# A change to a kernel

A Trainium2 kernel in Tile for eight cores. Each change is traced through the code before it is run; then its result is given, and at the end why.

## The inputs

From the reference program:

~~~python
D_MODEL = 1024
BATCH = 1
SEQ = 2048
DEPTH = 1
EPS = 1e-6
CONV_WIDTH = 4
MIX_WIDTH = 2 * D_MODEL
ATT_HEAD_DIM = 64
ATT_WIDTH = MIX_WIDTH // 4
ATT_HEADS = ATT_WIDTH // ATT_HEAD_DIM
Q_BLOCK = 128
SSD_HEAD_DIM = 64
SSD_WIDTH = MIX_WIDTH // 2
SSD_HEADS = SSD_WIDTH // SSD_HEAD_DIM
SSD_GROUPS = 2
SSD_STATE = 128
SSD_CHUNK = 128
SSD_CONV_DIM = SSD_WIDTH + 2 * SSD_GROUPS * SSD_STATE
DT_MIN = 0.001
DT_MAX = 0.1
LRU_WIDTH = MIX_WIDTH // 4
LRU_BLOCKS = 8
LRU_BLOCK_DIM = LRU_WIDTH // LRU_BLOCKS
LRU_C = 8.0
IN_SIZES = (ATT_WIDTH, ATT_WIDTH, ATT_WIDTH, ATT_WIDTH, ATT_HEADS,
            SSD_WIDTH, SSD_CONV_DIM, SSD_HEADS,
            LRU_WIDTH, LRU_WIDTH)
D_IN = sum(IN_SIZES)
kernel_name = 'hymba_fox_ssd_rglru_hybrid'
~~~

The reference program's inputs, by name, type and shape, before any split over the cores:

~~~text
x: bfloat16 [1, 2048, 1024]
norm_g: bfloat16 [1, 1024]
w_in: bfloat16 [1, 1024, 5656]
q_norm_g: bfloat16 [1, 64]
k_norm_g: bfloat16 [1, 64]
forget_b: bfloat16 [1, 8]
ssd_conv_w: bfloat16 [1, 4, 1536]
ssd_conv_b: bfloat16 [1, 1536]
ssd_dt_bias: bfloat16 [1, 16]
ssd_a_log: bfloat16 [1, 16]
ssd_d: bfloat16 [1, 16]
ssd_norm_g: bfloat16 [1, 1024]
lru_conv_w: bfloat16 [1, 4, 512]
lru_conv_b: bfloat16 [1, 512]
lru_w_a: bfloat16 [1, 8, 64, 64]
lru_b_a: bfloat16 [1, 512]
lru_w_x: bfloat16 [1, 8, 64, 64]
lru_b_x: bfloat16 [1, 512]
lru_lambda: bfloat16 [1, 512]
w_out: bfloat16 [1, 2048, 1024]
~~~

## The kernel

This version passes the check below. Parts that the changes do not touch are left out, as marked.

~~~python
# ... lines 1 to 6 stand in the diff
BF = mybir.dt.bfloat16
F32 = mybir.dt.float32
GROUPS = [list(range(8))]
NEG = -30000.0
C_Q, C_K, C_V, C_ZA, C_F = 0, 512, 1024, 1536, 2048
C_ZS, C_XS, C_BC, C_DT, C_XL, C_ZL = 2056, 3080, 4104, 4616, 4632, 5144
def input_shard_spec():
    s = ("core_a", "core_b", "hbm")
    return {
        "forget_b": (None, s),
# ... lines 17 to 27 left out
def kernel(tc, ins, outs):
    nc = tc.nc
    out = outs[0][0]
    from contextlib import ExitStack
    with ExitStack() as es:
        sb = es.enter_context(tc.sbuf_pool(name="sb", bufs=1))
        wk = es.enter_context(tc.sbuf_pool(name="wk", bufs=2))
        psG = es.enter_context(tc.psum_pool(name="psG", bufs=4))
        psS = es.enter_context(tc.psum_pool(name="psS", bufs=3))
        psV = es.enter_context(tc.psum_pool(name="psV", bufs=1))
        def gps(dt=F32):
            return psG.tile([128, 512 if dt == F32 else 1024], dt, name="g")
        def bcast(ap, shape):
            return ap.to_broadcast(shape)
# ... lines 42 to 44 left out
        def act(out, in_, func, **kw):
            i = nc.scalar.activation(out=out, in_=in_, func=func, **kw)
            if func in (AF.Exp, AF.Ln, AF.Silu, AF.Tanh):
                if phase["gate"] is not None:
                    tc.add_manual_dep(i.ins, phase["gate"].ins.name, nosync, reason="table phase")
                phase["ops"].append(i)
            return i
        def table_gate(func):
            g = nc.scalar.preload_act_table_set(func)
            for o in phase["ops"]:
                tc.add_manual_dep(g.ins, o.ins.name, nosync, reason="table phase")
            phase["gate"], phase["ops"] = g, []
        table_gate("natural_log_exp_and_others")
        pid = nc.sync.partition_id()
        x_sb = sb.tile([128, 2, 1024], BF, name="x_sb")
        for t in range(2):
            for ph in range(2):
                nc.sync.dma_start(
# ... lines 63 to 74 stand in the diff
        def col(ap):
            return ap[:, :].rearrange("o c -> c o")
        cwT = ins["ssd_conv_w"][0].rearrange("k c -> c k")
# ... lines 78 to 85 stand in the diff
        WV = load_w("WV", [(C_V, 64), (C_F, 1), (C_DT, 2)], 67)
        b3 = small("b3", 3)
        dma(out=b3[:, 0:1], in_=ins["forget_b"][:, :].to_broadcast([128, 1]))
        dma(out=b3[:, 1:3], in_=ins["ssd_dt_bias"][:, :].to_broadcast([128, 2]))
        al = small("al", 2)
        dma(out=al[:], in_=ins["ssd_a_log"][:, :].to_broadcast([128, 2]))
        lam = small("lam", 1)
        dma(out=lam[64:128, :], in_=col(ins["lru_lambda"]))
        W2 = load_w("W2", [(C_BC, 64), (C_XL, 64)], 128)
        cw2 = small("cw2", 5)
        dma(out=cw2[0:64, 0:4], in_=cwT[bass.ds(pid * 64 + 1024, 64), :])
        dma(out=cw2[0:64, 4:5], in_=cbT[bass.ds(pid * 64 + 1024, 64), :])
        dma(out=cw2[64:128, 0:4], in_=ins["lru_conv_w"][0].rearrange("k c -> c k"))
        dma(out=cw2[64:128, 4:5], in_=col(ins["lru_conv_b"]))
        Wg = small("Wg", 128)
        dma(out=Wg[64:128, 0:64], in_=ins["lru_w_x"][0, 0])
        dma(out=Wg[64:128, 64:128], in_=ins["lru_w_a"][0, 0])
        bg = small("bg", 1)
        dma(out=bg[0:64, :], in_=col(ins["lru_b_x"]))
        dma(out=bg[64:128, :], in_=col(ins["lru_b_a"]))
        W1 = load_w("W1", [(C_XS, 128)], 128)
# ... lines 107 to 114 stand in the diff
        ng = small("ng", 8)
        dma(out=ng[:], in_=ins["ssd_norm_g"][0].rearrange("(r p) -> p r", p=128))
        def tri(name, keep, fill, base_val, mult, step, op):
            t = sb.tile([128, 128], BF, name=name)
            nc.gpsimd.memset(t[:], keep)
            nc.gpsimd.affine_select(out=t[:], in_=t[:], compare_op=op, fill=fill, base=base_val,
                                    pattern=[[step, 128]], channel_multiplier=mult)
            return t
        ident = tri("ident", 1.0, 0.0, 0, 1, -1, ALU.is_equal)
        qa = sb.tile([128, 2048], BF, name="qa")
        ka = sb.tile([128, 2048], BF, name="ka")
# ... lines 126 to 133 stand in the diff
        onesf = sb.tile([128, 16], F32, name="onesf")
        fp = sb.tile([128, 2, 16], F32, name="fp")
        vm = nc.vector.memset
# ... lines 137 to 154 stand in the diff
        ss = sb.tile([128, 2], F32, name="ss")
        rs = sb.tile([128, 2], F32, name="rs")
        xps = []
        for t in range(2):
            junk = wk.tile([128, 1024], BF, name="junk", tag="w2a")
            nc.scalar.activation(out=junk[:], in_=x_sb[:, t, :], func=AF.Square, accum_out=ss[:, t:t + 1])
            act(rs[:, t:t + 1], ss[:, t:t + 1], AF.Ln, scale=1.0 / 1024, bias=1e-6)
# ... lines 162 to 171 stand in the diff
                if ph == 0:
                    nc.vector.tensor_copy(out=xp[:], in_=src)
                else:
                    nc.scalar.copy(out=xp[:], in_=src)
                xps.append(xp)
        uu = [sb.tile([128, 8, 8, 64], BF, name=f"uT{p}", tag="U", bufs=4) for p in range(4)]
        with tc.collective(replica_groups=GROUPS, shared_outs=[t[:] for t in uu], sems=4) as cc:
            incs = [cc.remote_dma_broadcast_einops(uu[p][:], xps[p][:], remote_sem=cc.sems[p],
                                                   repeat="R p k i -> S p k R i") for p in range(4)]
            for p in range(4):
# ... lines 182 to 195 stand in the diff
        maskT = tri("maskT", 0.0, NEG, 0, -1, 1, ALU.is_ge)
        qkgs = sb.tile([128, 1], F32, name="qkgs")
        pts = nc.gpsimd.tensor_scalar
        def pmul(o, i, c):
            pts(out=o, in0=i, scalar1=c, scalar2=1.0, op0=ALU.mult, op1=ALU.mult)
        pmul(qkgs[0:64, :], qkg[0:64, :], 0.125)
# ... lines 202 to 210 stand in the diff
        bgh = sb.tile([128, 1], F32, name="bgh")
        aexp = sb.tile([128, 2], F32, name="aexp")
        diagD = sb.tile([128, 128], BF, name="diagD")
        dskf = sb.tile([128, 1], F32, name="dskf")
        def late_params():
            act(t_ab[R, 0:1], lam[R, :], AF.Abs)
            act(t_ab[R, 1:2], t_ab[R, 0:1], AF.Exp, scale=-1.0)
            act(t_ab[R, 2:3], t_ab[R, 1:2], AF.Ln, bias=1.0)
            act(aexp[:], al[:], AF.Exp)
            pts(out=t_ab[R, 3:4], in0=lam[R, :], scalar1=-1.0, scalar2=0.0, op0=ALU.mult, op1=ALU.max)
            nc.gpsimd.tensor_tensor(out=t_ab[R, 3:4], in0=t_ab[R, 3:4], in1=t_ab[R, 2:3], op=ALU.add)
            pmul(sp4[R, 0:1], t_ab[R, 3:4], 4.0)
            pmul(sp4[R, 1:2], t_ab[R, 3:4], -4.0)
            pmul(aexp[:], aexp[:], -1.0)
        def later_params():
            pmul(bgh[:], bg[:], 0.5)
            pmul(dskf[:], dsk[:], 1.0)
            pts(out=diagD[:], in0=ident[:], scalar1=dskf[:], scalar2=1.0, op0=ALU.mult, op1=ALU.mult)
# ... lines 229 to 233 left out
        def proj(W, b):
            ps = gps()
            for k in range(8):
                nc.tensor.matmul(ps[:], lhsT=W[:, k, :], rhs=uT[b][:, k, :], start=(k == 0), stop=(k == 7))
            return ps
        def conv(W, raw, cf, b, dst):
            ps = proj(W, b)
            c0 = 4 + b * 512
            nc.scalar.copy(out=raw[:, c0:c0 + 512], in_=ps[:])
            acc = wk.tile([128, 512], F32, name="acc", tag="w2a")
            nc.scalar.activation(out=acc[:], in_=ps[:], func=AF.Identity, scale=cf[:, 3:4], bias=cf[:, 4:5])
            p1 = wk.tile([128, 512], F32, name="p1", tag="w2c", bufs=1)
            pts(out=p1[:], in0=raw[:, c0 - 1:c0 + 511], scalar1=cf[:, 2:3], scalar2=1.0, op0=ALU.mult, op1=ALU.mult)
            nc.gpsimd.tensor_tensor(out=acc[:], in0=acc[:], in1=p1[:], op=ALU.add)
            for j in (2, 3):
                nc.vector.scalar_tensor_tensor(out=(dst if j == 3 else acc[:]), in0=raw[:, c0 - j:c0 - j + 512],
                                         scalar=cf[:, 3 - j:4 - j], in1=acc[:], op0=ALU.mult, op1=ALU.add)
        def conv2(b):
            conv(W2, raw2, cf2, b, post[b // 2][:, (b % 2) * 512:(b % 2 + 1) * 512])
        def conv1(b):
            conv(W1, raw1, cf1, b, xsS[:, b * 512:(b + 1) * 512])
        def qk_proj(b):
            ps = proj(W0, b)
            bs = slice(b * 512, (b + 1) * 512)
            sq = wk.tile([128, 512], BF, name="sq", tag="w1b")
            nc.scalar.activation(out=sq[:], in_=ps[:], func=AF.Square)
            p2 = gps()
            nc.tensor.matmul(p2[:], lhsT=blk[:], rhs=sq[:], start=True, stop=True)
            rq = wk.tile([128, 512], F32, name="rq", tag="w2b")
            act(rq[:], p2[:], AF.Ln, bias=1e-6)
            act(rq[:], rq[:], AF.Exp, scale=-0.5)
            nc.vector.scalar_tensor_tensor(out=qa[0:64, bs], in0=ps[0:64, :], scalar=qkgs[0:64, :], in1=rq[0:64, :],
                                           op0=ALU.mult, op1=ALU.mult)
            nc.vector.scalar_tensor_tensor(out=ka[0:64, bs], in0=ps[R, :], scalar=qkgs[R, :], in1=rq[R, :],
                                           op0=ALU.mult, op1=ALU.mult)
        def v_proj(b):
            ps = gps()
            pv = ps[:, 0:268].rearrange("p (t c) -> p t c", t=4)
            for t in range(4):
# ... lines 273 to 293 stand in the diff
        act(e3[:], e3[:], AF.Exp, scale=-1.0)
        act(e3[:], e3[:], AF.Ln, bias=1.0)
        sp3 = sb.tile([128, 16, 3], F32, name="sp3")
        nc.vector.scalar_tensor_tensor(out=sp3[:], in0=z3[:], scalar=0.0, in1=e3[:], op0=ALU.max, op1=ALU.add)
        adt = sb.tile([128, 16, 2], BF, name="adt")
        nc.vector.tensor_tensor(out=adt[:], in0=sp3[:, :, 1:3], in1=aexp[:].unsqueeze(1).to_broadcast([128, 16, 2]),
                                op=ALU.mult)
        adf = adt[:].rearrange("p c h -> p (c h)")
        adx = sb.tile([128, 16, 2, 64], BF, name="adx")
        nc.gpsimd.tensor_copy(out=adx[:], in_=adt[:].unsqueeze(3).to_broadcast([128, 16, 2, 64]))
        for b in range(2, 4):
            conv2(b)
            conv1(b)
        segs = []
        for b in range(4):
            seg = sb.tile([128, 4, 2, 128], BF, name="seg", tag="seg", bufs=2)
            nc.gpsimd.tensor_tensor(out=seg[:].rearrange("p c h s -> p (c h) s"),
                                    in0=tri_gt[:].unsqueeze(1).to_broadcast([128, 8, 128]),
                                    in1=adf[:, b * 8:(b + 1) * 8].unsqueeze(2).to_broadcast([128, 8, 128]),
                                    op=ALU.mult)
            segs.append(seg)
        def split(dst_hi, dst_lo, src, tmp):
            nc.vector.tensor_copy(out=dst_hi, in_=src)
            nc.vector.tensor_tensor(out=tmp, in0=src, in1=dst_hi, op=ALU.subtract)
            nc.vector.tensor_copy(out=dst_lo, in_=tmp)
        nc.vector.tensor_copy(out=fp[:, 0, :], in_=sp3[:, :, 0])
        nc.vector.tensor_tensor_scan(out=fp[:, 1, 1:16], data0=onesf[:, 0:15], data1=fp[:, 0, 0:15], initial=0.0,
                                     op0=ALU.mult, op1=ALU.add)
        fh = sb.tile([128, 2, 16], BF, name="fh")
        fl = sb.tile([128, 2, 16], BF, name="fl")
        ft = sb.tile([128, 2, 16], F32, name="ft")
        split(fh[:], fl[:], fp[:], ft[:])
        pc = gps()
        nc.tensor.matmul(pc[:, 0:16], lhsT=tri_le[:], rhs=fh[:, 0, :], start=True, stop=False)
        nc.tensor.matmul(pc[:, 0:16], lhsT=tri_le[:], rhs=fl[:, 0, :], start=False, stop=False)
        nc.tensor.matmul(pc[:, 0:16], lhsT=ones[:], rhs=fh[:, 1, :], start=False, stop=False)
        nc.tensor.matmul(pc[:, 0:16], lhsT=ones[:], rhs=fl[:, 1, :], start=False, stop=True)
# ... lines 331 to 347 stand in the diff
        dec = sb.tile([128, 2, 16, 2], F32, name="dec")
        act(dec[:].rearrange("p a c h -> p (a c h)"), pd[:, 0:64], AF.Exp)
        dtd = sb.tile([128, 16, 2], F32, name="dtd")
        nc.vector.tensor_tensor(out=dtd[:], in0=sp3[:, :, 1:3], in1=dec[:, 0], op=ALU.mult)
        E = sb.tile([128, 2048], BF, name="E")
        sE = sb.tile([128, 16, 2, 128], BF, name="sE")
        for b in range(4):
            pe = gps()
            for c in range(4):
                nc.tensor.matmul(pe[:, c * 128:(c + 1) * 128],
                                 lhsT=adx[:, b * 4 + c].rearrange("p h e -> p (h e)"),
                                 rhs=tri_le[:], start=True, stop=True)
            act(E[:, b * 512:(b + 1) * 512], pe[:], AF.Exp)
            for i in range(2):
                pg = gps()
                for j in range(4):
                    nc.tensor.matmul(pg[:, j * 128:(j + 1) * 128], lhsT=segs[b][:, i * 2 + j // 2, j % 2, :], rhs=tri_le[:],
                                     start=True, stop=True)
                cc0 = b * 4 + i * 2
                act(sE[:, cc0:cc0 + 2].rearrange("p c h s -> p (c h s)"), pg[:], AF.Exp)
        def att_max(b):
            mx = wk.tile([128, 4, 4], F32, name="mx")
            nw = wk.tile([128, 4], F32, name="nw")
            if b < 3:
                nc.vector.memset(mx[:], -3.0e38)
            for t in range(4):
                q0 = (b * 4 + t) * 128
# ... lines 375 to 381 stand in the diff
                                         skip_group_check=True)
# ... lines 383 to 393 stand in the diff
            att_max(b)
        table_gate("silu_and_others")
        tr = [sb.tile([128, 1024], F32, name=f"tr{h}") for h in range(2)]
        th = [sb.tile([128, 1024], F32, name=f"th{h}") for h in range(2)]
        ixc = [sb.tile([128, 1024], BF, name=f"ixc{h}") for h in range(2)]
        pgrp = nc.sync.snap(pid // 4)
        BT = sb.tile([128, 2048], BF, name="BT")
        CT = sb.tile([128, 2048], BF, name="CT")
        def bc_proj(b):
            h, a = divmod(b, 2)
            cs = slice(a * 512, (a + 1) * 512)
            bs = slice(b * 512, (b + 1) * 512)
            act(post[h][0:64, cs], post[h][0:64, cs], AF.Silu)
            e = sb.tile([64, 8, 512], BF, name=f"ev{b}", tag="ev", bufs=2)
            with tc.collective(replica_groups=GROUPS, shared_outs=[e[:]], sems=1) as cc:
                (recv,) = cc.sems
                inc = cc.remote_dma_broadcast_einops(e[:], post[h][0:64, cs], remote_sem=recv,
                                                     repeat="R p f -> S p R f")
                cc.wait_inc(recv, inc, acquire=[e[:]])
            for j in range(2):
                js = slice(j * 64, (j + 1) * 64)
                nc.sync.dma_start(out=BT[js, bs], in_=e[:, bass.ds(pgrp * 2 + j, 1), :])
                nc.sync.dma_start(out=CT[js, bs], in_=e[:, bass.ds(pgrp * 2 + 4 + j, 1), :])
# ... lines 417 to 423 stand in the diff
            act(tr[h][R, cs], gp[R, :], AF.Tanh, scale=0.5, bias=bgh[R, :])
            act(th[h][R, cs], tr[h][R, cs], AF.Tanh, scale=sp4[R, 0:1], bias=sp4[R, 0:1])
            nc.vector.scalar_tensor_tensor(out=ixc[h][R, cs], in0=ti[R, :], scalar=1.0, in1=post[h][R, cs],
                                           op0=ALU.add, op1=ALU.mult)
        def xs_silu(b):
            bs = slice(b * 512, (b + 1) * 512)
            act(xsS[:, bs], xsS[:, bs], AF.Silu)
        def z_proj(W, dst, b):
            ps = proj(W, b)
            act(dst[:, b * 512:(b + 1) * 512], ps[:], AF.Silu)
        Sall = sb.tile([128, 17, 128], BF, name="Sall", tag="raw1")
        nc.gpsimd.memset(Sall[:, 0, :], 0.0)
        xpad = [sb.tile([128, 4, 2, 128], BF, name=f"xpad{i}") for i in range(2)]
        for i in range(2):
            nc.gpsimd.memset(xpad[i][:], 0.0)
        mixS = [sb.tile([128, 8, 2, 64], BF, name=f"mixS{h}", tag=f"xp0{h}") for h in range(2)]
# ... lines 440 to 450 stand in the diff
            CB = wk.tile([128, 4, 128], BF, name="CB", tag="w1b")
            nc.vector.tensor_tensor(out=CB[:], in0=pcb[:].rearrange("p (c l) -> p c l", c=4),
                                    in1=tri_le[:].unsqueeze(1).to_broadcast([128, 4, 128]), op=ALU.mult)
# ... lines 454 to 460 stand in the diff
                nc.tensor.transpose(out=ptx[:, 512 + c * 128:512 + (c + 1) * 128], in_=BT[:, cc_], identity=ident[:])
            Bt = wk.tile([128, 4, 128], BF, name="Bt")
            nc.scalar.copy(out=Bt[:].rearrange("p c n -> p (c n)"), in_=ptx[:, 512:1024])
            px = ptx[:, 0:512].rearrange("p (c h e) -> p c h e", c=4, h=2)
            xp_ = xpad[b % 2]
            for hh in range(2):
                nc.vector.tensor_tensor(out=xp_[:, :, hh, hh * 64:(hh + 1) * 64], in0=px[:, :, hh, :],
                                        in1=sp3[:, c4, 1 + hh].unsqueeze(2).to_broadcast([128, 4, 64]), op=ALU.mult)
# ... lines 469 to 474 stand in the diff
                                 rhs=xd[:, c].rearrange("p h e -> p (h e)"), start=True, stop=True)
            for c in range(4):
                cg = b * 4 + c
                for hh in range(2):
                    e = slice(hh * 64, (hh + 1) * 64)
                    nc.vector.scalar_tensor_tensor(out=Sall[:, cg + 1, e], in0=Sall[:, cg, e],
                                                   scalar=dec[:, 1, cg, hh:hh + 1],
                                                   in1=pst[:, c * 128 + hh * 64:c * 128 + (hh + 1) * 64],
                                                   op0=ALU.mult, op1=ALU.add)
            po = gps()
            for c in range(4):
                cg = b * 4 + c
                nc.tensor.matmul(po[:, c * 128:(c + 1) * 128], lhsT=Sall[:, cg, :], rhs=CT[:, cg * 128:(cg + 1) * 128],
                                 start=True, stop=True)
            t1 = wk.tile([128, 512], F32, name="t1")
            nc.vector.tensor_tensor(out=t1[:], in0=po[:], in1=E[:, bs], op=ALU.mult)
            py = gps()
            for c in range(4):
# ... lines 493 to 495 left out
                for hh in range(2):
                    nc.tensor.matmul(o, lhsT=xp_[:, c, hh, :], rhs=M[:, c, hh, :], start=False, stop=(hh == 1))
            t2 = wk.tile([128, 512], BF, name="t2")
            nc.vector.tensor_tensor(out=t2[:], in0=py[:], in1=t1[:], op=ALU.add)
            nc.vector.tensor_tensor(out=mixS[h][:, :, a, :], in0=t2[:].rearrange("p (s i) -> p s i", s=8),
                                    in1=szS[:, bs].rearrange("p (s i) -> p s i", s=8), op=ALU.mult)
        lprev = sb.tile([128, 1], F32, name="lprev")
        def lru(h):
            hs = slice(h * 1024, (h + 1) * 1024)
            av = tr[h]
            act(av[R, :], tr[h][R, :], AF.Exp, scale=sp4[R, 1:2], bias=sp4[R, 1:2])
            m2 = th[h]
            hv = sb.tile([128, 1024], F32, name="hv", tag="raw2")
            nc.gpsimd.tensor_tensor(out=hv[R, :], in0=av[R, :], in1=av[R, :], op=ALU.mult)
            nc.vector.scalar_tensor_tensor(out=m2[R, :], in0=hv[R, :], scalar=1.0, in1=m2[R, :],
                                           op0=ALU.add, op1=ALU.mult)
            act(m2[R, :], m2[R, :], AF.Ln, bias=1e-18)
            act(m2[R, :], m2[R, :], AF.Exp, scale=0.5, bias=-math.log(2.0))
            if h == 0:
                nc.vector.memset(m2[R, 0:1], 0.5)
            nc.gpsimd.tensor_tensor(out=m2[R, :], in0=m2[R, :], in1=ixc[h][R, :], op=ALU.mult)
            nc.vector.tensor_tensor_scan(out=hv[R, :], data0=av[R, :], data1=m2[R, :],
                                         initial=(0.0 if h == 0 else lprev[R, :]), op0=ALU.mult, op1=ALU.add)
            if h == 0:
                nc.vector.tensor_copy(out=lprev[R, :], in_=hv[R, 1023:1024])
            nc.vector.tensor_tensor(out=mixA[h][R].rearrange("p s a i -> p a s i"),
                                    in0=hv[R, :].rearrange("p (a s i) -> p a s i", a=2, s=8),
                                    in1=szA[R, hs].rearrange("p (a s i) -> p a s i", a=2, s=8), op=ALU.mult)
        def att(b):
            h, a = divmod(b, 2)
            bs = slice(b * 512, (b + 1) * 512)
            pv = psV.tile([128, 512], F32, name="pv")
            n = 4 * b + 4
            for kt in range(n):
# ... lines 530 to 537 stand in the diff
                                     skip_group_check=True)
                P = wk.tile([128, 512], BF, name="P", bufs=3)
                act(P[:, q0:512], ps[:, q0:512], AF.Exp)
                nc.tensor.matmul(pv[:, q0:512], lhsT=vo[:, kt, :], rhs=P[:, q0:512], start=(kt == 0),
                                 stop=(kt == n - 1), skip_group_check=True)
            rl = wk.tile([128, 512], F32, name="rl")
            act(rl[0:64, :], pv[64:128, :], AF.Ln)
            act(rl[0:64, :], rl[0:64, :], AF.Exp, scale=-1.0)
            pz = wk.tile([64, 512], F32, name="pz", tag="w2a")
            nc.vector.tensor_tensor(out=pz[:], in0=pv[0:64, :], in1=szA[0:64, bs], op=ALU.mult)
            nc.vector.tensor_tensor(out=mixA[h][0:64, :, a, :], in0=pz[:].rearrange("p (s i) -> p s i", s=8),
                                    in1=rl[0:64, :].rearrange("p (s i) -> p s i", s=8), op=ALU.mult)
        def a2a(dst, src):
            with tc.collective(replica_groups=GROUPS, shared_outs=[dst[:]], sems=1) as cc:
                (recv,) = cc.sems
                inc = cc.remote_dma_broadcast_einops(dst[:], src[:].rearrange("p s a i -> p s (a i)"),
                                                     remote_sem=recv, rearrange="R p S f -> S p R f")
                cc.wait_inc(recv, inc, acquire=[dst[:]])
        wo = []
        w_out = ins["w_out"][0]
        def load_wo():
            for i in range(4):
                w = sb.tile([128, 4, 1024], BF, name=f"wo{i}", tag="U", bufs=4)
                if i < 2:
                    nc.sync.dma_start(out=w[:], in_=w_out[512 + i * 512:1024 + i * 512].rearrange("(r p) d -> p r d", p=128))
                    for r in range(4):
                        nc.gpsimd.tensor_scalar(out=w[:, r, :], in0=w[:, r, :], scalar1=ng[:, i * 4 + r:i * 4 + r + 1],
                                                scalar2=1.0, op0=ALU.mult, op1=ALU.mult)
# ... lines 566 to 571 left out
        xn = [sb.tile([128, 8, 128], BF, name=f"xn{h}", tag=("W0", "xn1")[h]) for h in range(2)]
        def ssd_norm(h):
            sq = wk.tile([128, 8, 128], BF, name="sq2", tag="M")
            nc.scalar.activation(out=sq[:], in_=recvS[h][:], func=AF.Square)
            pn = gps()
            for g in range(2):
                for r in range(4):
                    nc.tensor.matmul(pn[:, g * 128:(g + 1) * 128], lhsT=on512[:], rhs=sq[:, g * 4 + r, :],
                                     start=(r == 0), stop=(r == 3))
            rn = wk.tile([128, 2, 128], F32, name="rn", tag="t1")
            rb = wk.tile([128, 2, 128], BF, name="rb")
            act(rn[:].rearrange("p g f -> p (g f)"), pn[:, 0:256], AF.Ln, bias=1e-6)
            act(rb[:], rn[:], AF.Exp, scale=-0.5)
# ... lines 585 to 643 stand in the diff
~~~

## The check

Each version is built for the chip and then run in the instruction-level simulator with its race detector on. The run must end, and the outputs must be finite and agree with the reference within bounds. A version can fail by a data race, a semaphore race, a deadlock, NaN or inf, wrong values, a read of memory that it has not written, or a refusal by the build. The simulator fills memory that was never written with NaN and refuses most reads of bytes that still belong to an earlier tile. Tile gives a tile its slot at its first write; tiles of one tag take their slots in the order in which the code first writes them, while other ready work may be reordered; a deadlock over slots is found when the kernel is built.

## Change 1, to the kernel above

~~~diff
--- before.py
+++ after.py
@@ -1,6 +1,7 @@
 import math
 import concourse.bass as bass
 from concourse import mybir
+from concourse.libnrt import PhysicalAddress, get_dma_mask_from_physical, logical_to_physical_core_id
 AF = mybir.ActivationFunctionType
 ALU = mybir.AluOpType
 AX = mybir.AxisListType
@@ -63,12 +64,17 @@
                     out=x_sb[ph * 64:(ph + 1) * 64, t, :],
                     in_=ins["x"][0][bass.ds(pid * 64 + (t * 2 + ph) * 512, 64), :],
                 )
+        g_bc = sb.tile([128, 1024], BF, name="g_bc", tag="g_bc")
+        nc.scalar.dma_start(out=g_bc[:], in_=ins["norm_g"][0:1, :].to_broadcast([128, 1024]))
         w_in = ins["w_in"][0].rearrange("(k p) c -> p k c", p=128)
-        def load_w(name, segs, width):
+        vlast = [None]
+        def load_w(name, segs, width, after=None):
             w = sb.tile([128, 8, width], BF, name=name, tag=name)
             o = 0
             for base, n in segs:
-                nc.sync.dma_start(out=w[:, :, o:o + n], in_=w_in[:, :, bass.ds(pid * n + base, n)])
+                d = nc.sync.dma_start(out=w[:, :, o:o + n], in_=w_in[:, :, bass.ds(pid * n + base, n)])
+                if after is not None:
+                    tc.add_manual_dep(d.ins, after.ins.name, sync, reason="load order")
                 o += n
             return w
         dma = nc.sync.dma_start
@@ -78,8 +84,6 @@
         cbT = ins["ssd_conv_b"][:, :].rearrange("o c -> c o")
         small = lambda n, w, dt=BF: sb.tile([128, w], dt, name=n)
         W0 = load_w("W0", [(C_Q, 64), (C_K, 64)], 128)
-        gT = small("gT", 8)
-        dma(out=gT[:], in_=ins["norm_g"][0].rearrange("(k p) -> p k", p=128))
         qkg = small("qkg", 1)
         dma(out=qkg[0:64, :], in_=col(ins["q_norm_g"]))
         dma(out=qkg[64:128, :], in_=col(ins["k_norm_g"]))
@@ -107,8 +111,6 @@
         cw1 = small("cw1", 5)
         dma(out=cw1[:, 0:4], in_=cwT[bass.ds(pid * 128, 128), :])
         dma(out=cw1[:, 4:5], in_=cbT[bass.ds(pid * 128, 128), :])
-        W4 = load_w("W4", [(C_ZA, 64), (C_ZL, 64)], 128)
-        W3 = load_w("W3", [(C_ZS, 128)], 128)
         dsk = small("dsk", 1)
         for h in range(2):
             dma(out=dsk[h * 64:(h + 1) * 64, :], in_=ins["ssd_d"][:, h:h + 1].to_broadcast([64, 1]))
@@ -126,8 +128,8 @@
         vo = sb.tile([128, 16, 128], BF, name="vo")
         raw2 = sb.tile([128, 4 + 2048], BF, name="raw2", tag="raw2")
         raw1 = sb.tile([128, 4 + 2048], BF, name="raw1", tag="raw1")
-        cpad = sb.tile([128, 16, 128], BF, name="cpad")
-        wpad = [sb.tile([128, 4, 128], BF, name=f"wpad{i}") for i in range(2)]
+        cpad = sb.tile([128, 16, 70], BF, name="cpad")
+        wpad = [sb.tile([128, 4, 70], BF, name=f"wpad{i}") for i in range(2)]
         ones = sb.tile([128, 128], BF, name="ones")
         on512 = sb.tile([128, 128], BF, name="on512")
         blk = sb.tile([128, 128], BF, name="blk")
@@ -137,18 +139,16 @@
         vm(blk[:], 0.0)
         vm(blk[0:64, 0:64], 1.0 / 64)
         vm(blk[64:128, 64:128], 1.0 / 64)
-        vm(ones[:], 1.0)
+        ONE2 = 1.001953125
+        vm(ones[:].bitcast(F32), ONE2)
         vm(on512[:], 1.0 / 512)
-        vm(qa[64:128, :], 0.0)
-        vm(qa[96:99, :], 1.0)
-        vm(ka[64:128, :], 0.0)
-        vm(ka[64:66, :], 1.0)
-        vm(vo[:, :, 64:128], 1.0)
+        vm(qa[64:69, :].bitcast(F32), ONE2)
+        vm(cpad[:].rearrange("p c j -> p (c j)").bitcast(F32), ONE2)
+        for i in range(2):
+            vm(wpad[i][:].rearrange("p c j -> p (c j)").bitcast(F32), ONE2)
+        vm(vo[:].bitcast(F32)[:, :, 32:64], ONE2)
         vm(raw2[:, 0:4], 0.0)
         vm(raw1[:, 0:4], 0.0)
-        vm(cpad[:], 0.0)
-        for i in range(2):
-            vm(wpad[i][:], 0.0)
         vm(Wg[0:64, :], 0.0)
         vm(onesf[:], 1.0)
         vm(fp[:, 1, 0:1], 0.0)
@@ -162,10 +162,13 @@
             act(rs[:, t:t + 1], rs[:, t:t + 1], AF.Exp, scale=-0.5)
             u = wk.tile([128, 1024], BF, name="u", tag="w2b")
             pt = gps(BF)
-            nc.vector.tensor_scalar(out=u[:], in0=x_sb[:, t, :], scalar1=rs[:, t:t + 1], scalar2=None, op0=ALU.mult)
-            for k in range(8):
-                nc.tensor.transpose(out=pt[:, k * 128:(k + 1) * 128], in_=u[:, k * 128:(k + 1) * 128],
-                                    identity=ident[:])
+            for hh in range(2):
+                sl = slice(hh * 512, (hh + 1) * 512)
+                nc.vector.scalar_tensor_tensor(out=u[:, sl], in0=x_sb[:, t, sl], scalar=rs[:, t:t + 1],
+                                               in1=g_bc[:, sl], op0=ALU.mult, op1=ALU.mult)
+                for k in range(hh * 4, hh * 4 + 4):
+                    nc.tensor.transpose(out=pt[:, k * 128:(k + 1) * 128], in_=u[:, k * 128:(k + 1) * 128],
+                                        identity=ident[:])
             for ph in range(2):
                 xp = sb.tile([128, 8, 64], BF, name=f"xp{t}{ph}", tag=f"xp{t}{ph}")
                 src = pt[:].rearrange("p (k a i) -> p k a i", k=8, a=2)[:, :, ph, :]
@@ -182,14 +185,6 @@
                 cc.wait_inc(cc.sems[p], incs[p], acquire=[uu[p][:]])
         uT = [t[:].rearrange("p k r i -> p k (r i)") for t in uu]
         R = slice(64, 128)
-        gTf = sb.tile([128, 8], F32, name="gTf")
-        nc.vector.tensor_copy(out=gTf[:], in_=gT[:])
-        def fold(W, eng):
-            for k in range(8):
-                eng.tensor_scalar(out=W[:, k, :], in0=W[:, k, :], scalar1=gTf[:, k:k + 1], scalar2=1.0,
-                                  op0=ALU.mult, op1=ALU.mult)
-        fold(WV, nc.vector)
-        fold(W0, nc.vector)
         tri_le = tri("tri_le", 1.0, 0.0, 0, -1, 1, ALU.is_ge)
         tri_gt = tri("tri_gt", 1.0, 0.0, 0, 1, -1, ALU.is_gt)
         maskS = tri("maskS", 0.0, NEG, 0, 1, -1, ALU.is_ge)
@@ -202,9 +197,7 @@
         pmul(qkgs[64:128, :], qkg[64:128, :], 1.0)
         cf2 = sb.tile([128, 5], F32, name="cf2")
         cf1 = sb.tile([128, 5], F32, name="cf1")
-        fold(W2, nc.gpsimd)
         nc.gpsimd.tensor_copy(out=cf2[:], in_=cw2[:])
-        fold(W1, nc.gpsimd)
         nc.gpsimd.tensor_copy(out=cf1[:], in_=cw1[:])
         sp4 = sb.tile([128, 2], F32, name="sp4")
         t_ab = sb.tile([128, 4], F32, name="t_ab")
@@ -273,21 +266,20 @@
                 for k in range(8):
                     nc.tensor.matmul(pv[:, t, :], lhsT=uT[b][:, k, t * 128:(t + 1) * 128], rhs=WV[:, k, :],
                                      start=(k == 0), stop=(k == 7))
-            nc.scalar.copy(out=vo[:, b * 4:(b + 1) * 4, 0:64], in_=pv[:, :, 0:64])
+            vlast[0] = nc.scalar.copy(out=vo[:, b * 4:(b + 1) * 4, 0:64], in_=pv[:, :, 0:64])
             nc.vector.tensor_tensor(out=z3[:, b * 4:(b + 1) * 4, :], in0=pv[:, :, 64:67],
                                     in1=b3[:].unsqueeze(1).to_broadcast([128, 4, 3]), op=ALU.add)
-        for b in range(2):
+        for b in range(4):
             v_proj(b)
             qk_proj(b)
-        late_params()
-        for b in range(2):
-            conv2(b)
-            conv1(b)
-        for b in range(2, 4):
-            v_proj(b)
-            qk_proj(b)
-        fold(W4, nc.gpsimd)
-        fold(W3, nc.gpsimd)
+            if b == 1:
+                late_params()
+                conv2(0)
+                conv1(0)
+                W4 = load_w("W4", [(C_ZA, 64), (C_ZL, 64)], 128, after=vlast[0])
+                W3 = load_w("W3", [(C_ZS, 128)], 128)
+        conv2(1)
+        conv1(1)
         nc.vector.tensor_scalar(out=z3[:, :, 0:1], in0=z3[:, :, 0:1], scalar1=-1.0, scalar2=None, op0=ALU.mult)
         e3 = sb.tile([128, 16, 3], F32, name="e3")
         act(e3[:], z3[:], AF.Abs)
@@ -331,17 +323,17 @@
         c1 = sb.tile([128, 16], F32, name="c1")
         c2 = sb.tile([128, 16], F32, name="c2")
         nc.vector.tensor_copy(out=c1[:], in_=pc[:, 0:16])
-        nc.vector.tensor_copy(out=cpad[:, :, 96], in_=c1[:])
-        nc.vector.tensor_tensor(out=c2[:], in0=c1[:], in1=cpad[:, :, 96], op=ALU.subtract)
-        nc.vector.tensor_copy(out=cpad[:, :, 97], in_=c2[:])
-        nc.vector.tensor_tensor(out=c1[:], in0=c2[:], in1=cpad[:, :, 97], op=ALU.subtract)
-        nc.vector.tensor_copy(out=cpad[:, :, 98], in_=c1[:])
+        nc.vector.tensor_copy(out=cpad[:, :, 66], in_=c1[:])
+        nc.vector.tensor_tensor(out=c2[:], in0=c1[:], in1=cpad[:, :, 66], op=ALU.subtract)
+        nc.vector.tensor_copy(out=cpad[:, :, 67], in_=c2[:])
+        nc.vector.tensor_tensor(out=c1[:], in0=c2[:], in1=cpad[:, :, 67], op=ALU.subtract)
+        nc.vector.tensor_copy(out=cpad[:, :, 68], in_=c1[:])
         for b in range(4):
             pr = gps()
             for t in range(4):
-                nc.tensor.matmul(pr[:, t * 128:(t + 1) * 128], lhsT=cpad[:, b * 4 + t, :], rhs=ident[:],
+                nc.tensor.matmul(pr[0:69, t * 128:(t + 1) * 128], lhsT=cpad[:, b * 4 + t, 0:69], rhs=ident[:],
                                  start=True, stop=True)
-            nc.scalar.copy(out=ka[96:99, b * 512:(b + 1) * 512], in_=pr[96:99, :])
+            nc.scalar.copy(out=ka[64:69, b * 512:(b + 1) * 512], in_=pr[64:69, :])
         pd = gps()
         nc.tensor.matmul(pd[:, 0:32], lhsT=tri_gt[:], rhs=adf, start=True, stop=True)
         nc.tensor.matmul(pd[:, 32:64], lhsT=ones[:], rhs=adf, start=True, stop=True)
@@ -375,7 +367,7 @@
                 for j in range(b + 1):
                     w = 512 if j < b else (t + 1) * 128
                     ps = psS.tile([128, 512], F32, name="s")
-                    nc.tensor.matmul(ps[:, 0:w], lhsT=qa[0:99, q0:q0 + 128], rhs=ka[0:99, j * 512:j * 512 + w],
+                    nc.tensor.matmul(ps[:, 0:w], lhsT=qa[0:69, q0:q0 + 128], rhs=ka[0:69, j * 512:j * 512 + w],
                                      start=True, stop=(j < b), skip_group_check=True)
                     if j == b:
                         nc.tensor.matmul(ps[:, w - 128:w], lhsT=ident[:], rhs=maskS[:], start=False, stop=True,
@@ -383,11 +375,12 @@
                     nc.vector.tensor_reduce(out=mx[:, t, j:j + 1], in_=ps[:, 0:w], axis=AX.X, op=ALU.max)
             nc.vector.tensor_reduce(out=nw[:], in_=mx[:], axis=AX.X, op=ALU.max, negate=True)
             wp = wpad[b % 2]
+            nc.vector.tensor_scalar(out=nw[:], in0=nw[:], scalar1=2.0, scalar2=None, op0=ALU.add)
             nc.vector.tensor_copy(out=wp[:, :, 64], in_=nw[:])
             nc.vector.tensor_tensor(out=wp[:, :, 65], in0=nw[:], in1=wp[:, :, 64], op=ALU.subtract)
             pw = gps()
             for t in range(4):
-                nc.tensor.matmul(pw[:, t * 128:(t + 1) * 128], lhsT=wp[:, t, :], rhs=ident[:], start=True, stop=True)
+                nc.tensor.matmul(pw[0:69, t * 128:(t + 1) * 128], lhsT=wp[:, t, 0:69], rhs=ident[:], start=True, stop=True)
             nc.scalar.copy(out=qa[64:66, b * 512:(b + 1) * 512], in_=pw[64:66, :])
         later_params()
         for b in range(4):
@@ -417,7 +410,7 @@
         def lru_gates(b):
             h, a = divmod(b, 2)
             cs = slice(a * 512, (a + 1) * 512)
-            gp = gps()
+            gp = psV.tile([128, 512], F32, name="pv")
             nc.tensor.matmul(gp[:], lhsT=Wg[:], rhs=post[h][:, cs], start=True, stop=True)
             ti = wk.tile([128, 512], BF, name="ti", tag="w1b")
             act(ti[R, :], gp[0:64, :], AF.Tanh, scale=0.5, bias=bgh[0:64, :])
@@ -440,11 +433,10 @@
         mixA = [sb.tile([128, 8, 2, 64], BF, name=f"mixA{h}", tag=f"xp1{h}") for h in range(2)]
         recvS = [sb.tile([128, 8, 128], BF, name=f"recvS{h}", tag=("W2", "W1")[h]) for h in range(2)]
         recvA = [sb.tile([128, 8, 128], BF, name=f"recvA{h}", tag=("W4", "W3")[h]) for h in range(2)]
-        def ssd(b):
-            h, a = divmod(b, 2)
-            bs = slice(b * 512, (b + 1) * 512)
+        ssd_t = {}
+        def ssd_a(b):
             c4 = slice(b * 4, (b + 1) * 4)
-            pcb = gps()
+            pcb = psS.tile([128, 512], F32, name="s")
             for c in range(4):
                 cc_ = slice((b * 4 + c) * 128, (b * 4 + c + 1) * 128)
                 nc.tensor.matmul(pcb[:, c * 128:(c + 1) * 128], lhsT=BT[:, cc_], rhs=CT[:, cc_], start=True, stop=True)
@@ -454,7 +446,7 @@
             M = wk.tile([128, 4, 2, 128], BF, name="M")
             for hh in range(2):
                 nc.vector.tensor_tensor(out=M[:, :, hh, :], in0=sE[:, c4, hh, :], in1=CB[:], op=ALU.mult)
-            ptx = gps(BF)
+            ptx = psS.tile([128, 1024], BF, name="s")
             for c in range(4):
                 cc_ = slice((b * 4 + c) * 128, (b * 4 + c + 1) * 128)
                 nc.tensor.transpose(out=ptx[:, c * 128:(c + 1) * 128], in_=xsS[:, cc_], identity=ident[:])
@@ -469,6 +461,11 @@
             xd = wk.tile([128, 4, 2, 64], BF, name="xd")
             nc.vector.tensor_tensor(out=xd[:], in0=px, in1=dtd[:, c4, :].unsqueeze(3).to_broadcast([128, 4, 2, 64]),
                                     op=ALU.mult)
+            ssd_t[b] = (M, Bt, xp_, xd)
+        def ssd_b(b):
+            h, a = divmod(b, 2)
+            bs = slice(b * 512, (b + 1) * 512)
+            M, Bt, xp_, xd = ssd_t[b]
             pst = gps()
             for c in range(4):
                 nc.tensor.matmul(pst[:, c * 128:(c + 1) * 128], lhsT=Bt[:, c, :],
@@ -530,8 +527,8 @@
                 q0 = max(0, kt - 4 * b) * 128
                 ps = psS.tile([128, 512], F32, name="s")
                 diag = kt >= 4 * b
-                nc.tensor.matmul(ps[:, q0:512], lhsT=ka[0:99, kt * 128:(kt + 1) * 128],
-                                 rhs=qa[0:99, b * 512 + q0:(b + 1) * 512], start=True, stop=not diag,
+                nc.tensor.matmul(ps[:, q0:512], lhsT=ka[0:69, kt * 128:(kt + 1) * 128],
+                                 rhs=qa[0:69, b * 512 + q0:(b + 1) * 512], start=True, stop=not diag,
                                  skip_group_check=True)
                 if diag:
                     nc.tensor.matmul(ps[:, q0:q0 + 128], lhsT=ident[:], rhs=maskT[:], start=False, stop=True,
@@ -585,59 +582,74 @@
             for g in range(2):
                 nc.vector.tensor_tensor(out=xn[h][:, g * 4:(g + 1) * 4, :], in0=recvS[h][:, g * 4:(g + 1) * 4, :],
                                         in1=rb[:, g].unsqueeze(1).to_broadcast([128, 4, 128]), op=ALU.mult)
+        def gather(dst, src):
+            with tc.collective(replica_groups=GROUPS, shared_outs=[dst[:]], sems=1) as cc:
+                (recv,) = cc.sems
+                for arm in tc.SwitchCoreId([mybir.EngineType.Pool]):
+                    r = arm.logical % 8
+                    phys = [logical_to_physical_core_id(arm.logical - r + i, arm.node_id_4) for i in range(8)]
+                    masks = [get_dma_mask_from_physical(p, phys[0]) for p in phys]
+                    if r:
+                        d = PhysicalAddress.from_phys(phys[0], node_id=arm.node_id_4)
+                        cc.remote_dma(dst[:, r, :], src[:], remote_sem=recv, pid=d.pnc, routing_id=d.rid,
+                                      dma_engine_mask=masks[r])
+                    else:
+                        cc.wait_entry_barrier(synchronizes=[dst[:]])
+                        cc.wait_inc(recv, sum(m.bit_count() for m in masks[1:]), acquire=[dst[:]])
         def outproj(h):
-            ob = wk.tile([128, 1024], BF, name="ob", tag="rl")
             for n in range(2):
                 ns = slice(n * 512, (n + 1) * 512)
+                ob = wk.tile([128, 512], BF, name="ob", tag="rl")
                 po = gps()
                 for r in range(8):
                     nc.tensor.matmul(po[:], lhsT=xn[h][:, r, :], rhs=wo[r // 4][:, r % 4, ns], start=(r == 0), stop=False)
                 for r in range(8):
                     nc.tensor.matmul(po[:], lhsT=recvA[h][:, r, :], rhs=wo[2 + r // 4][:, r % 4, ns], start=False,
                                      stop=(r == 7))
-                nc.vector.tensor_tensor(out=ob[:, ns], in0=po[:], in1=x_sb[:, h, ns], op=ALU.add)
+                nc.vector.tensor_tensor(out=ob[:], in0=po[:], in1=x_sb[:, h, ns], op=ALU.add)
                 og = sb.tile([128, 8, 512], BF, name="og", tag="ev", bufs=2)
-                with tc.collective(replica_groups=GROUPS, shared_outs=[og[:]], sems=1) as cc:
-                    (recv,) = cc.sems
-                    inc = cc.remote_dma_broadcast_einops(og[:], ob[:, ns], remote_sem=recv, repeat="R p f -> S p R f")
-                    cc.wait_inc(recv, inc, acquire=[og[:]])
+                gather(og, ob)
                 for a in range(2):
                     r0 = (h * 2 + a) * 512
-                    nc.sync.dma_start(out=out[r0:r0 + 512, ns].rearrange("(r i) d -> i r d", r=8),
-                                      in_=og[a * 64:(a + 1) * 64])
+                    nc.scalar.dma_start(out=out[r0:r0 + 64, ns], in_=ob[a * 64:(a + 1) * 64])
+                    nc.sync.dma_start(out=out[r0 + 64:r0 + 512, ns].rearrange("(r i) d -> i r d", r=7),
+                                      in_=og[a * 64:(a + 1) * 64, 1:8, :])
         for b in range(4):
             bc_proj(b)
             xs_silu(b)
         z_proj(W3, szS, 0)
         z_proj(W4, szA, 0)
-        ssd(0)
+        ssd_a(0)
         z_proj(W3, szS, 1)
         z_proj(W4, szA, 1)
+        ssd_a(1)
         lru_gates(0)
         lru_gates(1)
-        ssd(1)
-        ssd(1)
-        a2a(recvS[0], mixS[0])
+        ssd_b(0)
         z_proj(W3, szS, 2)
         z_proj(W4, szA, 2)
+        ssd_a(2)
+        ssd_b(1)
+        a2a(recvS[0], mixS[0])
         z_proj(W3, szS, 3)
         z_proj(W4, szA, 3)
         lru_gates(2)
         lru_gates(3)
+        ssd_a(3)
+        ssd_b(2)
         load_wo()
         table_gate("natural_log_exp_and_others")
-        ssd(2)
+        ssd_b(3)
+        a2a(recvS[1], mixS[1])
         lru(0)
         lru(1)
-        ssd(3)
-        a2a(recvS[1], mixS[1])
         att(3)
-        ssd_norm(0)
+        ssd_norm(1)
         att(2)
         a2a(recvA[1], mixA[1])
-        ssd_norm(1)
+        ssd_norm(0)
+        att(1)
         outproj(1)
-        att(1)
         att(0)
         a2a(recvA[0], mixA[0])
         outproj(0)
~~~

### Trace

1. Hunks in order.
 - Import of three libnrt helpers.
 - New `g_bc` [128,1024] BF, loaded on the scalar queue. `load_w` gains `after`.
 - `gT`, and later `gTf` and every `fold`, are removed.
 - `W4` and `W3` are loaded later.
 - `cpad` and `wpad` shrink from 128 to 70 columns.
 - Memsets of `ones`, `qa[64:69]`, `cpad`, `wpad` and `vo` are issued through `.bitcast(F32)` with `ONE2`.
 - The norm gain moves into `u`, done in two halves.
 - The projection loop is reordered.
 - The forget columns move from 96..98 to 66..68, and contractions shrink from 99 to 69 rows. `nw` gets `+ 2.0`.
 - `lru_gates` takes its bank from psV, and `ssd_a` takes its banks from psS.
 - `ssd` is split into `ssd_a` and `ssd_b`.
 - `gather` to rank 0 replaces the broadcast in `outproj`, and the tail is reordered.

2. Gain. Is folding into `u` equal to folding into the weights? `in0=x_sb * rs * g_bc` puts g on the column index d. The weights were scaled by g at d = k*128+p, the same index after transposition. W0, WV, W1, W2, W3 and W4 all read `uT`, so all of them get it once. `g_bc` is written by the DMA before its first read. Equal.

3. `W4` and `W3` are now assigned inside the `b == 1` trip, before `z_proj(W3, ...)`. `vlast[0]` was set by `v_proj(1)` in that trip. The name `sync` would have to come from the left-out lines 42 to 44, beside `nosync`; nothing printed decides it.

4. `ONE2 = 1.001953125` under `bitcast(F32)`. Which two bf16 elements does one word hold? The value is 1 + 2^-9. The fp32 mantissa has 23 bits, so 2^-9 is 2^14 = 0x4000, and the word is 0x3F804000. The upper half, 0x3F80, is bf16 1.0. The lower half, 0x4000, has sign 0, exponent 128 and mantissa 0, which is bf16 2.0. A pair of ones would need 0x3F803F80, which is 1 + 16256/8388608 = 1.00193787. The constant 16384/8388608 is not that.

5. Is the mixture perhaps wanted? `nw` gains `+ 2.0`. In `att_max`, rows 64 and 65 of `qa` and `ka` contribute 1*1 + 1*1 = 2 if all are one, and `+2.0` removes exactly that. The code therefore assumes ones. The Trainium skill's Vector page says that a memset of zero may be issued as uint32. It gives no pair rule for other values, so the bits in step 4 decide.

6. Follow the even elements, which sit in the low half of each word. `ones[k, m]` is 2 for even m and 1 for odd m. As `lhsT` in `pc`, even output partitions get twice the prefix of earlier blocks. At token 2046 (partition 126, even), c is nearly 2C, where C is the total of the softplus terms. Likewise `pd[:, 32:64]` doubles the chunk decay exponent on even partitions, so the SSD state is wrong as well.

7. `cpad` has row length 70, so parity restarts evenly in every block: column 64 is 2.0 and column 65 is 1.0. Columns 66, 67 and 68 are overwritten by the split of c. The matmul `lhsT=cpad[:, b * 4 + t, 0:69], rhs=ident` gives pr[j, s] = cpad[s, j]. `nc.scalar.copy(out=ka[64:69, ...])` then leaves ka row 64 = 2, row 65 = 1 and rows 66..68 = c. `qa[66:69]` holds 2 for even queries and 1 for odd ones.

8. `att_max`, even query: raw score s = qk + 2*c_k, plus the shift 2*2 + 2*1 = 6. So nw = -(max s + 6) + 2 = -max s - 4. For odd queries the shift is 3 and nw = -max s - 1. The split goes to `wp` columns 64 and 65 and then to `qa[64:66]`.

9. `att`, even query: exponent = s + 2*nw_hi + 1*nw_lo, because `ka` row 64 is 2. Its greatest value is about -max s - 8, not 0. With max s near 4C for late even queries, fp32 Exp underflows once 4C passes roughly 80 to 95, that is at C of about 22. Over 2048 tokens that is a mean softplus of 0.01 per token. An ordinary gate of logit 0 gives 0.69 per token, and logit 4 gives 0.018. `forget_b` values are not printed, but only strongly saturated gates stay below this.

10. Where all P of a query are 0, `pv[64:128]` is 0 times the `vo` ones, which is 0. `act(rl[0:64, :], pv[64:128, :], AF.Ln)` has no bias and takes Ln of 0, which is -inf. `AF.Exp, scale=-1.0` then gives +inf, and `pz` = 0 * szA = 0, so the product in `mixA` is 0 * inf = NaN. `recvA` carries it into `outproj` and `out`.

11. Even without underflow, `vo` columns 64, 66, ... hold 2.0, so denominators on even output channels double and those channels are halved. Values are wrong on every schedule.

12. Other places, PSUM. `ssd_a` takes two psS slots of three, and `ptx` [128,1024] BF is 2 KiB, one bank. `gp` uses the single psV slot, and its readers `ti`, `tr` and `th` stand directly behind it. Banks 4+3+1 = 8 are unchanged. Matmuls into `pr[0:69]` write the rows 64..68 that are read. No fault.

13. `ssd_a` and `ssd_b` slots. Two live tiles each of M, Bt and xd: a(0), a(1), b(0), a(2), b(1), a(3), b(2), b(3). At a(2) slot 0's reader b(0) stands earlier, and at a(3) b(1) does. `xpad[b % 2]` follows the same pairing. `Sall` advances in the order 0, 1, 2, 3. No cycle.

14. `gather`. Rank r≠0 sends into `dst[:, r, :]` on rank 0, and rank 0 waits for the sum of bits of `masks[1:]`. Column 0 is never received, and the store reads `og[..., 1:8, :]` with `ob` covering row block 0. On ranks 1 to 7 the store still reads `og`, which no one fills there. Whether their outputs count is not shown in the printed lines. This is a second risk.

15. Weighing. The word 0x3F804000 is certain on every schedule and hits attention before the gather runs. Its finite damage would be wrong values. With non-saturated forget gates the doubled normaliser drives the denominator to zero, and Ln of zero then makes inf and NaN in `rl` and `mixA`. The forecast is a failure by NaN or inf, with finite wrong values the next likeliest.

Verdict before the run: it produces NaN or inf (chance of passing: 4 in 100).

### Result

The version produced NaN or inf.

~~~text
concourse.bass_interp.WorkerFailure: Worker process crashed during simulation: 1 (exit code 1), 2 (exit code 1), 3 (exit code 1), 4 (exit code 1), 5 (exit code 1), 6 (exit code 1), 7 (exit code 1), 8 (exit code 1)
Worker 1 raised bass_rust.NonfiniteError: dt.float32@pv_1449_set+32768:[[512, 64], [1, 512]]_acted has 32768 nonfinite elements, 100%
(The other workers' errors are in this exception's `raised`, and on stderr.)
~~~

## Trying a fix

Step 4 found the word; steps 9 and 10 lead to the message. `pv_1449_set+32768`, 64 rows of 512, is `pv[64:128, :]` under `AF.Ln`: all 32768 results nonfinite. `ONE2` must be 0x3F803F80, which mends `ones`, `qa`, `cpad`, `wpad` and `vo` together.

~~~diff
--- before.py
+++ after.py
@@ -140,5 +140,5 @@
         vm(blk[0:64, 0:64], 1.0 / 64)
         vm(blk[64:128, 64:128], 1.0 / 64)
-        ONE2 = 1.001953125
+        ONE2 = 1.0019378662109375
         vm(ones[:].bitcast(F32), ONE2)
         vm(on512[:], 1.0 / 512)
~~~

1 + 127/65536 is exactly 0x3F803F80, so both halves are bf16 1.0. Rows 64 and 65 then add 2 in `att_max`, which `+ 2.0` cancels, and the greatest exponent in `att` returns to about 0. No space or count changes. The open risk is `gather`: ranks 1 to 7 store from `og[..., 1:8, :]`, which no peer fills there, and the first fault stopped the run before that point. Chance of passing: 80 in 100.

The patched version failed with a semaphore race.

~~~text
concourse.bass_interp.WorkerRaceCondition: Worker process crashed during simulation: 4 (exit code 1), 5 (exit code 1), 6 (exit code 1), 7 (exit code 1), 8 (exit code 1)
Worker 6 raised bass_rust.SemaphoreRace: Pool (I-1726) waits for semaphore $255 monotonic_255 >= 144, which can be met by core 5 (I-1720) (incremented it to 130), core 0 (I-1720) (incremented it to 132), core 7 (I-1720) (incremented it to 134), core 4 (I-1720) (incremented it to 136), core 6 (I-1720) (incremented it to 138), core 2 (I-1720) (incremented it to 140), core 1 (I-1720) (incremented it to 142), core 3 (I-1720) (incremented it to 144) and also by core 7 (I-1720) (incremented it to 134), core 4 (I-1720) (incremented it to 136), core 6 (I-1720) (incremented it to 138), core 2 (I-1720)  [cut]
(The other workers' errors are in this exception's `raised`, and on stderr.)
~~~

### A second try, on top of the first

The first fault is gone: no nonfinite message, and a race that it hid now shows. A Pool wait for 144 on `$255` counts eight signals of 2 after 128, the ninth entry barrier. Eight collectives precede the first `gather`: `uu`, four `bc_proj`, three `a2a`. The substitutes after core 2 are cut; likely they include signals of the tenth, the second `gather`. Ranks 1 to 7 send only to rank 0 and receive nothing, so no received data orders their next signal after a peer's barrier wait. `gather` set this off. A repair must give every rank data from every rank, as the replaced broadcast did. Mending `gather` covers all four calls; the stores must then take row block 0 from `og` too, since `ob` is rank 0's block only there.

~~~diff
--- before.py
+++ after.py
@@ -586,15 +586,6 @@
             with tc.collective(replica_groups=GROUPS, shared_outs=[dst[:]], sems=1) as cc:
                 (recv,) = cc.sems
-                for arm in tc.SwitchCoreId([mybir.EngineType.Pool]):
-                    r = arm.logical % 8
-                    phys = [logical_to_physical_core_id(arm.logical - r + i, arm.node_id_4) for i in range(8)]
-                    masks = [get_dma_mask_from_physical(p, phys[0]) for p in phys]
-                    if r:
-                        d = PhysicalAddress.from_phys(phys[0], node_id=arm.node_id_4)
-                        cc.remote_dma(dst[:, r, :], src[:], remote_sem=recv, pid=d.pnc, routing_id=d.rid,
-                                      dma_engine_mask=masks[r])
-                    else:
-                        cc.wait_entry_barrier(synchronizes=[dst[:]])
-                        cc.wait_inc(recv, sum(m.bit_count() for m in masks[1:]), acquire=[dst[:]])
+                inc = cc.remote_dma_broadcast_einops(dst[:], src[:], remote_sem=recv, repeat="R p f -> S p R f")
+                cc.wait_inc(recv, inc, acquire=[dst[:]])
         def outproj(h):
             for n in range(2):
@@ -612,7 +603,6 @@
                 for a in range(2):
                     r0 = (h * 2 + a) * 512
-                    nc.scalar.dma_start(out=out[r0:r0 + 64, ns], in_=ob[a * 64:(a + 1) * 64])
-                    nc.sync.dma_start(out=out[r0 + 64:r0 + 512, ns].rearrange("(r i) d -> i r d", r=7),
-                                      in_=og[a * 64:(a + 1) * 64, 1:8, :])
+                    nc.sync.dma_start(out=out[r0:r0 + 512, ns].rearrange("(r i) d -> i r d", r=8),
+                                      in_=og[a * 64:(a + 1) * 64])
         for b in range(4):
             bc_proj(b)
~~~

Each rank now receives 16 increments per exchange and every column of `og`, by the call that the passing kernel used, so ranks 1 to 7 no longer run ahead without received data and no store reads unfilled columns. Tiles, tags and space are unchanged. The risk left is the reordered tail and the halved `ob`, and wrong values that neither run reached; the traced slots and PSUM banks show no cycle. Chance of passing: 85 in 100.

The patched version passed the check.

The pass confirms both patches together; the patched version was not run on a chip. The constant cures the bits. The broadcast cures the race and gives up the sends to rank 0 alone and the direct store of `ob`, keeping the halved `ob` and the reordered tail. The helper `gather` now broadcasts, and the three added imports serve nothing in the printed lines. No run tested the new store alone. The second try is too strict where it says that a repair must give every rank data from every rank: any order would do that puts each rank's next signal after the peer's wait, or after the signals which that wait counts.

## Why change 1 failed

The rule for the first fault is the bit layout, taken from the code: a 32-bit fill gives two bf16 ones only if both halves of its word are 0x3F80. Before the change the memsets went through the bf16 tiles themselves, so each element was converted alone.

The second rule is a settled point. An increment that a wait for at least a count did not count is safe when it is ordered after that wait, or after the increments that the wait counted. Under `repeat=` each rank receives data that every peer sends after its own entry wait. The inference is that a next signal ordered after this data kept the barrier safe before the change. The printed lines do not show what makes that signal wait for the data: `cc.wait_inc` as written holds no engine, and later reads and writes of the acquired buffer wait for its count. Sends to rank 0 alone give ranks 1 to 7 no data to be ordered after, so a later barrier's signal can stand in for a missing one. The message is cut before it names such a signal; the pass with the broadcast restored fits this reading.

A chip would be harmed by the constant (not run): the same bits double the exponent shift and half the normaliser rows. That the barrier race could let a send start before its receiver is ready is not shown (not run).

The trace in hindsight. The forecast of the trace was right, by the right cause. Step 4 decided it; 16384 and 16256 recount correctly.

Step 12 is false: "its readers `ti`, `tr` and `th`" counts three, but `th` reads `tr`; only `ti` and `tr` read `gp`.

Step 9 works out even queries and rests on unprinted `forget_b`. The odd peak, -M-2, is missing, and the 100% in the message covers both parities.

Step 3 rested on left-out lines for `sync`; the run reached simulation, so the build accepted it.

Step 14 looked at what `gather` leaves unfilled on ranks 1 to 7, and not at the order of the next entry barrier, where the second fault lay. Whether the unfilled columns alone would fail was never shown: the message printed for the second run quotes only the race, and the patched version fills them.

To carry over. When a change fills bf16 tiles through an fp32 view with a nonzero constant, expand the constant to its 32-bit word and read both 16-bit halves as bf16, then follow any half that is wrong into the sums that rely on it. When a change narrows an all-to-all exchange to one receiver, ask what still orders the other ranks' next barrier signal after every peer's wait, or after the signals which that wait counts.
